# Constant construction moved beside the RWKV projection, a direct first expert gather, and filler matmuls in the MoE routing phase

A Trainium2 kernel in raw Bass, reviewed for correctness before it was run.

## The reference

~~~python
import math
import jax
import jax.numpy as jnp
from jax import lax
import numpy as np
D_MODEL = 1024
BATCH = 1
SEQ = 512
DEPTH = 2
N_A_LAYERS = DEPTH // 2
N_B_LAYERS = DEPTH - N_A_LAYERS
NORM_EPS = 1e-6
RWKV_HEAD = 64
RWKV_HEADS = D_MODEL // RWKV_HEAD
DECAY_LORA = max(32, int(round(1.8 * (D_MODEL ** 0.5) / 32)) * 32)
AAA_LORA = max(32, int(round(1.8 * (D_MODEL ** 0.5) / 32)) * 32)
GATE_LORA = max(32, int(round(0.6 * (D_MODEL ** 0.8) / 32)) * 32)
GN_EPS = RWKV_HEAD * 1e-5
N_SHIFT_MIX = 6
DIL_PATTERNS = ((128, 1), (512, 4), (2048, 16))
N_DIL_GROUPS = len(DIL_PATTERNS)
DIL_HEADS = 8
DIL_HEAD_DIM = 64
Q_WIDTH = N_DIL_GROUPS * DIL_HEADS * DIL_HEAD_DIM
ATTN_OUT_WIDTH = DIL_HEADS * DIL_HEAD_DIM
N_EXPERT_GROUPS = 4
EXPERTS_PER_GROUP = 4
N_EXPERTS = N_EXPERT_GROUPS * EXPERTS_PER_GROUP
TOP_K_INNER = 2
EXPERT_HIDDEN = D_MODEL // 2
kernel_name = "yoco_rwkv7_dilated_hmoe"
def rmsnorm(x, g):
    xf = x.astype(jnp.float32)
    y = xf * lax.rsqrt(jnp.mean(xf * xf, axis=-1, keepdims=True) + NORM_EPS)
    return y.astype(x.dtype) * g
def rwkv7_time_mix(x, mu, w_r, w_k, w_v, w0, w1, w2, a0, a1, a2, g1, g2,
                   k_k, k_a, r_k, ln_w, ln_b, w_o):
    bsz, seq, d = x.shape
    f32 = jnp.float32
    xx = jnp.pad(x, ((0, 0), (1, 0), (0, 0)))[:, :-1] - x
    xr, xw, xk, xv, xa, xg = [x + xx * mu[i] for i in range(N_SHIFT_MIX)]
    r = xr @ w_r
    k = xk @ w_k
    v = xv @ w_v
    w_log = -jax.nn.softplus(-(w0 + jnp.tanh(xw @ w1) @ w2)) - 0.5
    a = jax.nn.sigmoid(a0 + (xa @ a1) @ a2)
    g = jax.nn.sigmoid(xg @ g1) @ g2
    def heads(t):
        return t.astype(f32).reshape(bsz, seq, RWKV_HEADS, RWKV_HEAD)
    r, k, v, a, w_log = heads(r), heads(k), heads(v), heads(a), heads(w_log)
    k_k_h = k_k.astype(f32).reshape(RWKV_HEADS, RWKV_HEAD)
    k_a_h = k_a.astype(f32).reshape(RWKV_HEADS, RWKV_HEAD)
    kk = k * k_k_h
    kk = kk / jnp.maximum(jnp.sqrt(jnp.sum(kk * kk, axis=-1, keepdims=True)), 1e-12)
    k = k * (1.0 + (a - 1.0) * k_a_h)
    decay = jnp.exp(-jnp.exp(w_log))
    b = kk * a
    def step(state, inp):
        r_t, dec_t, k_t, v_t, kk_t, b_t = inp
        sa = jnp.einsum("bhvk,bhk->bhv", state, kk_t)
        state = (state * dec_t[:, :, None, :]
                 - sa[..., None] * b_t[:, :, None, :]
                 + v_t[..., None] * k_t[:, :, None, :])
        y_t = jnp.einsum("bhvk,bhk->bhv", state, r_t)
        return state, y_t
    tm = lambda t: jnp.moveaxis(t, 1, 0)
    state0 = jnp.zeros((bsz, RWKV_HEADS, RWKV_HEAD, RWKV_HEAD), f32)
    _, y = lax.scan(step, state0, (tm(r), tm(decay), tm(k), tm(v), tm(kk), tm(b)))
    y = jnp.moveaxis(y, 0, 1)
    mean = jnp.mean(y, axis=-1, keepdims=True)
    var = jnp.mean(jnp.square(y - mean), axis=-1, keepdims=True)
    y = ((y - mean) * lax.rsqrt(var + GN_EPS)).reshape(bsz, seq, d)
    y = y * ln_w.astype(f32) + ln_b.astype(f32)
    bonus = jnp.sum(r * k * r_k.astype(f32), axis=-1, keepdims=True) * v
    y = y + bonus.reshape(bsz, seq, d)
    return (y * g.astype(f32)).astype(x.dtype) @ w_o
def dilated_window_group(q, k, v, window, dilation):
    bsz, seq, nh, hd = q.shape
    n_keys = window // dilation
    span = dilation * n_keys
    s_pad = -(-seq // span) * span
    sub_len = s_pad // dilation
    n_blk = sub_len // n_keys
    scale = 1.0 / math.sqrt(hd)
    def to_sub(t):
        t = jnp.pad(t, ((0, 0), (0, s_pad - seq), (0, 0), (0, 0)))
        t = jnp.moveaxis(t.reshape(bsz, sub_len, dilation, nh, hd), 2, 1)
        return t.reshape(bsz, dilation, n_blk, n_keys, nh, hd)
    def with_prev(t):
        prev = jnp.pad(t, ((0, 0), (0, 0), (1, 0), (0, 0), (0, 0), (0, 0)))[:, :, :-1]
        return jnp.concatenate([prev, t], axis=3)
    qb = to_sub(q)
    kc = with_prev(to_sub(k))
    vc = with_prev(to_sub(v))
    s = jnp.einsum("brnqhd,brnkhd->brnhqk", qb, kc,
                   preferred_element_type=jnp.float32) * scale
    q_loc = jnp.arange(n_keys)[:, None]
    k_loc = jnp.arange(2 * n_keys)[None, :]
    band = (k_loc >= q_loc) & (k_loc <= q_loc + n_keys)
    not_before_start = (jnp.arange(n_blk)[:, None] > 0) | (jnp.arange(2 * n_keys)[None, :] >= n_keys)
    mask = band[None, :, :] & not_before_start[:, None, :]
    s = jnp.where(mask[None, None, :, None, :, :], s, jnp.finfo(jnp.float32).min)
    m = jnp.max(s, axis=-1, keepdims=True)
    p = jnp.exp(s - m)
    l = jnp.sum(p, axis=-1, keepdims=True)
    o = jnp.einsum("brnhqk,brnkhd->brnqhd", p / l, vc.astype(jnp.float32))
    lse = (m + jnp.log(l))[..., 0]
    o = jnp.moveaxis(o.reshape(bsz, dilation, sub_len, nh, hd), 1, 2)
    o = o.reshape(bsz, s_pad, nh, hd)[:, :seq]
    lse = jnp.transpose(lse, (0, 1, 2, 4, 3)).reshape(bsz, dilation, sub_len, nh)
    lse = jnp.moveaxis(lse, 1, 2).reshape(bsz, s_pad, nh)[:, :seq]
    return o, lse
def dilated_attention(xn, k_sh, v_sh, w_q, w_o):
    bsz, seq, _ = xn.shape
    q = (xn @ w_q).reshape(bsz, seq, N_DIL_GROUPS, DIL_HEADS, DIL_HEAD_DIM)
    outs, lses = [], []
    for gi, (window, dilation) in enumerate(DIL_PATTERNS):
        o, lse = dilated_window_group(q[:, :, gi], k_sh[:, :, gi], v_sh[:, :, gi], window, dilation)
        outs.append(o)
        lses.append(lse)
    alpha = jax.nn.softmax(jnp.stack(lses, axis=0), axis=0)
    o = jnp.sum(alpha[..., None] * jnp.stack(outs, axis=0), axis=0)
    return o.reshape(bsz, seq, ATTN_OUT_WIDTH).astype(xn.dtype) @ w_o
def hier_moe(x, w_grp, b_grp, w_exp, b_exp, w_gate, w_up, w_down):
    f32 = jnp.float32
    bsz, seq, d = x.shape
    t = x.reshape(bsz * seq, d)
    n_tok = t.shape[0]
    grp_logits = (t @ w_grp).astype(f32) + b_grp.astype(f32)
    grp_prob = jax.nn.softmax(grp_logits, axis=-1)
    grp = jnp.argmax(grp_logits, axis=-1)
    p_grp = jnp.take_along_axis(grp_prob, grp[:, None], axis=-1)
    exp_logits = ((t @ w_exp).astype(f32) + b_exp.astype(f32)).reshape(
        n_tok, N_EXPERT_GROUPS, EXPERTS_PER_GROUP)
    sel = jnp.take_along_axis(exp_logits, grp[:, None, None], axis=1)[:, 0]
    top_v, top_i = lax.top_k(sel, TOP_K_INNER)
    top_w = jax.nn.softmax(top_v, axis=-1)
    within = jnp.sum(jax.nn.one_hot(top_i, EXPERTS_PER_GROUP, dtype=f32) * top_w[..., None], axis=1)
    gate = (jax.nn.one_hot(grp, N_EXPERT_GROUPS, dtype=f32)[:, :, None]
            * within[:, None, :] * p_grp[:, :, None]).reshape(n_tok, N_EXPERTS).astype(x.dtype)
    y = jnp.zeros_like(t)
    for e in range(N_EXPERTS):
        hdn = jax.nn.silu(t @ w_gate[e]) * (t @ w_up[e])
        y = y + gate[:, e:e + 1] * (hdn @ w_down[e])
    return y.reshape(bsz, seq, d)
def setup_inputs(seed: int = 0) -> dict:
    key = jax.random.key(seed)
    ks = iter(jax.random.split(key, 64))
    f32 = jnp.float32
    D = D_MODEL
    def nrm(shape, scale):
        return jax.random.normal(next(ks), shape, f32) * scale
    def unif(shape, lo, hi):
        return jax.random.uniform(next(ks), shape, f32, minval=lo, maxval=hi)
    NA, NB = N_A_LAYERS, N_B_LAYERS
    F = EXPERT_HIDDEN
    return {
        "x": nrm((BATCH, SEQ, D), 1.0),
        "norm_mix_g": 1.0 + nrm((DEPTH, D), 0.02),
        "norm_ffn_g": 1.0 + nrm((DEPTH, D), 0.02),
        "rwkv_mu": unif((NA, N_SHIFT_MIX, D), 0.0, 1.0),
        "rwkv_w_r": nrm((NA, D, D), D ** -0.5),
        "rwkv_w_k": nrm((NA, D, D), D ** -0.5),
        "rwkv_w_v": nrm((NA, D, D), D ** -0.5),
        "rwkv_w0": unif((NA, D), -4.0, 1.0),
        "rwkv_w1": nrm((NA, D, DECAY_LORA), D ** -0.5),
        "rwkv_w2": nrm((NA, DECAY_LORA, D), 0.1 * DECAY_LORA ** -0.5),
        "rwkv_a0": nrm((NA, D), 0.1),
        "rwkv_a1": nrm((NA, D, AAA_LORA), D ** -0.5),
        "rwkv_a2": nrm((NA, AAA_LORA, D), 0.1 * AAA_LORA ** -0.5),
        "rwkv_g1": nrm((NA, D, GATE_LORA), D ** -0.5),
        "rwkv_g2": nrm((NA, GATE_LORA, D), GATE_LORA ** -0.5),
        "rwkv_k_k": 0.85 + nrm((NA, D), 0.02),
        "rwkv_k_a": 1.0 + nrm((NA, D), 0.02),
        "rwkv_r_k": nrm((NA, RWKV_HEADS, RWKV_HEAD), 0.1),
        "rwkv_ln_w": 1.0 + nrm((NA, D), 0.02),
        "rwkv_ln_b": nrm((NA, D), 0.02),
        "rwkv_w_o": nrm((NA, D, D), D ** -0.5),
        "kv_norm_g": 1.0 + nrm((D,), 0.02),
        "w_kv": nrm((D, 2 * Q_WIDTH), D ** -0.5),
        "attn_w_q": nrm((NB, D, Q_WIDTH), D ** -0.5),
        "attn_w_o": nrm((NB, ATTN_OUT_WIDTH, D), ATTN_OUT_WIDTH ** -0.5),
        "moe_w_grp": nrm((DEPTH, D, N_EXPERT_GROUPS), D ** -0.5),
        "moe_b_grp": nrm((DEPTH, N_EXPERT_GROUPS), 0.01),
        "moe_w_exp": nrm((DEPTH, D, N_EXPERTS), D ** -0.5),
        "moe_b_exp": nrm((DEPTH, N_EXPERTS), 0.01),
        "moe_w_gate": nrm((DEPTH, N_EXPERTS, D, F), D ** -0.5),
        "moe_w_up": nrm((DEPTH, N_EXPERTS, D, F), D ** -0.5),
        "moe_w_down": nrm((DEPTH, N_EXPERTS, F, D), F ** -0.5),
        "final_norm_g": 1.0 + nrm((D,), 0.02),
    }
def reference(x, norm_mix_g, norm_ffn_g, rwkv_mu, rwkv_w_r, rwkv_w_k, rwkv_w_v,
              rwkv_w0, rwkv_w1, rwkv_w2, rwkv_a0, rwkv_a1, rwkv_a2, rwkv_g1, rwkv_g2,
              rwkv_k_k, rwkv_k_a, rwkv_r_k, rwkv_ln_w, rwkv_ln_b, rwkv_w_o,
              kv_norm_g, w_kv, attn_w_q, attn_w_o,
              moe_w_grp, moe_b_grp, moe_w_exp, moe_b_exp, moe_w_gate, moe_w_up, moe_w_down,
              final_norm_g):
    bsz, seq, _ = x.shape
    h = x
    k_sh = None
    v_sh = None
    for layer in range(DEPTH):
        xn = rmsnorm(h, norm_mix_g[layer])
        if layer < N_A_LAYERS:
            i = layer
            h = h + rwkv7_time_mix(xn, rwkv_mu[i], rwkv_w_r[i], rwkv_w_k[i], rwkv_w_v[i],
                                   rwkv_w0[i], rwkv_w1[i], rwkv_w2[i],
                                   rwkv_a0[i], rwkv_a1[i], rwkv_a2[i],
                                   rwkv_g1[i], rwkv_g2[i], rwkv_k_k[i], rwkv_k_a[i],
                                   rwkv_r_k[i], rwkv_ln_w[i], rwkv_ln_b[i], rwkv_w_o[i])
        else:
            i = layer - N_A_LAYERS
            h = h + dilated_attention(xn, k_sh, v_sh, attn_w_q[i], attn_w_o[i])
        h = h + hier_moe(rmsnorm(h, norm_ffn_g[layer]), moe_w_grp[layer], moe_b_grp[layer],
                         moe_w_exp[layer], moe_b_exp[layer], moe_w_gate[layer],
                         moe_w_up[layer], moe_w_down[layer])
        if layer == N_A_LAYERS - 1:
            kv = rmsnorm(h, kv_norm_g) @ w_kv
            k_sh = kv[..., :Q_WIDTH].reshape(bsz, seq, N_DIL_GROUPS, DIL_HEADS, DIL_HEAD_DIM)
            v_sh = kv[..., Q_WIDTH:].reshape(bsz, seq, N_DIL_GROUPS, DIL_HEADS, DIL_HEAD_DIM)
    return rmsnorm(h, final_norm_g)
_drawn_inputs = setup_inputs
def setup_inputs(seed=0):
    import zlib
    import numpy as np
    out = dict(_drawn_inputs(seed))
    spreads = {}
    factors = {'rwkv_w1': 4.179,
     'rwkv_w2': 4.622,
     'rwkv_k_k': 3.472,
     'rwkv_k_a': 2.738,
     'kv_norm_g': 8.0,
     'moe_b_grp': 3.224,
     'moe_b_exp': 3.411,
     'final_norm_g': 2.738}
    for name, (base, spread) in spreads.items():
        noise = np.random.default_rng([zlib.crc32(name.encode()), seed]).standard_normal(out[name].shape)
        drawn = base * np.exp(spread * noise) if base else spread * noise
        out[name] = jnp.asarray(drawn.astype(out[name].dtype))
    for name, factor in factors.items():
        out[name] = (out[name] * factor).astype(out[name].dtype)
    return out
~~~

## The kernel before

This version passed the check below.

Parts that the change does not touch are left out, as marked.

~~~python
import concourse.bass as bass
from concourse import mybir
from contextlib import ExitStack
fp32 = mybir.dt.float32
i32 = mybir.dt.int32
fp32r = mybir.dt.float32r
ALU = mybir.AluOpType
ACT = mybir.ActivationFunctionType
AX = mybir.AxisListType
P = 128
T = 512
D = 1024
J = T // P
KT = D // P
HD = 64
H = D // HD
LORA = 64
GLORA = 160
C = 64
NC = T // C
SLAB = 4096
NORM_EPS = 1e-6
GN_EPS = HD * 1e-5
DECAY = float(-(2.718281828459045 ** -0.5))
MU, W0, A0, KK_, KA_, RK_, GMIX, GFFN, GKV = 0, 48, 56, 64, 72, 80, 88, 104, 120
class Chain:
# ... lines 27 to 32 left out
    def wait(self):
        self.eng.wait_ge(self.sem, self.base + self.n)
    def link(self, ins):
        self.inc(ins)
        self.wait()
    def enter(self, i, per):
        self.before, self.per = self.base + self.n, per
        self.base, self.n = i * per + self.before, 0
    def leave(self, times):
        assert self.n == self.per, f"{self.n} signals an iteration, not {self.per}"
        self.base, self.n = self.before + times * self.per, 0
# ... lines 44 to 47 left out
def router_load(sp, g, io, layer):
    rows = lambda x: io[x][layer].rearrange("(k p) n -> p k n", p=P)
    sp.dma_start(g["gain"][:, :], io["norm_ffn_g"][layer:layer + 1, :].to_broadcast([P, D])).then_inc(g["moe_in"], 16)
    sp.dma_start(g["wr"][:, :, 0:4], rows("moe_w_grp")).then_inc(g["moe_in"], 16)
    sp.dma_start(g["wr"][:, :, 4:20], rows("moe_w_exp")).then_inc(g["moe_in"], 16)
    sp.dma_start(g["br"][:, 0:4], io["moe_b_grp"][layer:layer + 1, :].to_broadcast([P, 4])).then_inc(g["moe_in"], 16)
    sp.dma_start(g["br"][:, 4:20], io["moe_b_exp"][layer:layer + 1, :].to_broadcast([P, 16])).then_inc(g["moe_in"], 16)
class Scope(ExitStack):
    def __init__(self, nc, stage):
        super().__init__()
        self.nc, self.stage, self.sems = nc, stage + "_", []
        self.callback(self.clear)
    def clear(self):
        if self.sems:
            self.nc.clear_and_free_semaphores(self.sems)
            self.nc.all_engine_barrier()
    def sb(self, name, shape, dt=fp32):
        return self.enter_context(self.nc.sbuf_tensor(self.stage + name, shape, dt))
    def ps(self, name, shape, dt=fp32):
        return self.enter_context(self.nc.psum_tensor(self.stage + name, shape, dt))
    def sem(self, name):
        self.sems.append(self.nc.alloc_semaphore(self.stage + name))
        return self.sems[-1]
def rwkv_project(nc, io, g, rw):
    with Scope(nc, "project") as s:
        xT = s.sb("xT", [P, KT, T + 1])
        xx = s.sb("xx", [P, KT, T])
        xm = s.sb("xm", [P, KT, T])
        xtemp = s.sb("xtemp", [P, 2, T])
        xhi, xlo = (s.sb(n, [P, KT, T], fp32r) for n in ["xhi", "xlo"])
        raw = [g["h"][:, 2 * i:2 * i + 2, :].rearrange("p a b -> p (a b)").rearrange("p (k n) -> p k n", k=4) for i in range(2)]
        whi = [s.sb(f"whi{i}", [P, 4, 512], fp32r) for i in range(2)]
        wlo = [s.sb(f"wlo{i}", [P, 4, 512], fp32r) for i in range(2)]
        lh = g["gain"][:, :].rearrange("p (a b) -> p a b", a=2)
        parrow = s.sb("parrow", [P, P])
        ss = s.sb("ss", [P, J])
        rstd = s.sb("rstd", [P, J])
        r, k, w, a = rw["r"], rw["k"], rw["w"], rw["a"]
        flat = lambda t: t[:, :, :].rearrange("p a b -> p (a b)")
# ... lines 87 to 114 left out
        ORDER = "vkr"
# ... lines 116 to 132 left out
                act.wait_ge(temp_ok, KT * q + kt + 1)
                nc.scalar.activation(xhi[:, kt, :], xtemp[:, kt % 2, :], ACT.Copy).then_inc(xh_ok, 1)
        def x_lo(dve, q, half):
            mu = MU + KT * dict(order)[ORDER[q]]
            def mix(kt):
                if KT * q + kt >= 2:
                    dve.wait_ge(xl_ok, KT * q + kt - 1)
                nc.vector.scalar_tensor_tensor(out=xtemp[:, kt % 2, :], in0=xx[:, kt, :], scalar=g["par"][:, mu + kt:mu + kt + 1],
                                               in1=xT[:, kt, 1:T + 1], op0=ALU.mult, op1=ALU.add).then_inc(temp_ok, 1)
            mix(4 * half)
            for kt in range(4 * half, 4 * half + 4):
                if kt < 4 * half + 3:
                    mix(kt + 1)
                dve.wait_ge(xh_ok, KT * q + kt + 1)
                nc.vector.tensor_tensor(xlo[:, kt, :], xtemp[:, kt % 2, :], xhi[:, kt, :].bitcast(fp32), ALU.subtract).then_inc(xl_ok, 1)
        block = s.enter_context(nc.Block())
        @block.sync
        def _(sp):
            sp.dma_start(xtok, io["x"].rearrange("b (j p) d -> p (b j) d", p=P)).then_inc(x_in, 16)
            rows = [(MU, io["rwkv_mu"].rearrange("a m (k c) -> (a m k) c", c=P)), (W0, io["rwkv_w0"].rearrange("a (k c) -> (a k) c", c=P)),
                    (A0, io["rwkv_a0"].rearrange("a (k c) -> (a k) c", c=P)), (KK_, io["rwkv_k_k"].rearrange("a (k c) -> (a k) c", c=P)),
                    (KA_, io["rwkv_k_a"].rearrange("a (k c) -> (a k) c", c=P)),
                    (RK_, io["rwkv_r_k"].rearrange("a (k b) c -> (a k) (b c)", b=2)),
                    (GMIX, io["norm_mix_g"].rearrange("a (k c) -> (a k) c", c=P)),
                    (GFFN, io["norm_ffn_g"].rearrange("a (k c) -> (a k) c", c=P)),
                    (GKV, io["kv_norm_g"].rearrange("(k c) -> k c", c=P))]
            for at, src in rows:
                sp.dma_start(parrow[at:at + src.shape[0], :], src).then_inc(par_in, 16)
            sp.wait_ge(tr, KT)
            sp.dma_start(g1, io["rwkv_g1"][0].rearrange("(k p) n -> p k n", p=P)).then_inc(lora_g, 16)
            sp.dma_start(g2[:, 0, :], io["rwkv_g2"][0, 0:P, :]).then_inc(lora_g, 16)
            sp.dma_start(g2[0:GLORA - P, 1, :], io["rwkv_g2"][0, P:GLORA, :]).then_inc(lora_g, 16)
# ... lines 165 to 189 left out
        def _(pe):
            pe.wait_ge(par_in, 16 * 9)
            nc.tensor.transpose(bank[7][:, 0:P], parrow[:, :], g["ident"][:, :]).then_inc(par_tr, 1)
            pe.wait_ge(par_ok, 1)
            for j in range(J):
# ... lines 195 to 207 left out
            for i, (name, mu) in enumerate(order):
# ... lines 209 to 214 left out
                if name == "g":
# ... lines 216 to 225 left out
                    for j in range(J):
                        for half in range(2):
                            b = begin(u)
                            nc.tensor.matmul(b[:, :], lh[:, 0, P * j:P * j + P], g2[:, 0, 512 * half:512 * half + 512], start=True, stop=False)
                            nc.tensor.matmul(b[:, :], lh[0:GLORA - P, 1, P * j:P * j + P], g2[0:GLORA - P, 1, 512 * half:512 * half + 512],
                                             start=False, stop=True).then_inc(unit, 1)
                            u += 1
                elif name in ORDER:
# ... lines 234 to 254 left out
                elif name in "wa":
# ... lines 256 to 266 left out
                    for m in range(KT):
                        b = begin(u)
                        nc.tensor.matmul(b[:, :], l2[:, P * m:P * m + P], hid, start=True, stop=True).then_inc(unit, 1)
                        u += 1
        def share(who, name, lo, hi):
# ... lines 272 to 300 left out
        def _(act):
            act.wait_ge(x_in, 16)
            for j in range(J):
                nc.scalar.activation(xx[:, 0:2, :].rearrange("p a b -> p (a b)"), xtok[:, j, :], ACT.Square, accum_out=ss[:, j:j + 1]).then_inc(sumsq, 1)
                act.wait_ge(sumsq, j + 1)
            nc.scalar.activation(ss[:, :], ss[:, :], ACT.Sqrt, scale=1.0 / D, bias=g["eps"][:, 0:1]).then_inc(rms, 1)
            act.wait_ge(par_ok, 1)
            for kt in range(0, KT, 2):
# ... lines 309 to 336 left out
        def _(dve):
# ... lines 338 to 343 left out
            for j in range(J):
                nc.vector.tensor_scalar(xhat[:, j, :], xtok[:, j, :], rstd[:, j:j + 1], None, ALU.mult).then_inc(xhat_ok, 1)
            dve.wait_ge(par_ok, 1)
            for kt in range(1, KT, 2):
                dve.wait_ge(tr, kt + 1)
                nc.vector.tensor_scalar(xT[:, kt, 1:T + 1], bank[kt][:, :], g["par"][:, GMIX + kt:GMIX + kt + 1], None, ALU.mult).then_inc(ev_t, 1)
            dve.wait_ge(ev_t, KT)
            dve.wait_ge(zero_ok, 1)
# ... lines 352 to 385 left out
def rwkv_operands(nc, io, g, rw):
    with Scope(nc, "operands") as s:
# ... lines 388 to 405 left out
        def _(dve):
# ... lines 407 to 412 left out
            for i in range(2):
                nc.vector.tensor_scalar(hsel[:, :, i], par[:, RK_:RK_ + KT], g["blockones"][:, HD * i:HD * i + 1], None, ALU.mult).then_inc(small, 1)
            for m in range(KT):
                nc.vector.tensor_scalar(n[:, m, :], k[:, m, :], par[:, KK_ + m:KK_ + m + 1], None, ALU.mult).then_inc(n_ok, 1)
            ch.wait()
            for m in range(KT):
# ... lines 419 to 436 left out
        def _(pool):
            ch = Chain(pool, pool_order)
            nc.gpsimd.memset(g["gain"][:, :], 0.0).then_inc(zero_ok, 1)
            for m, pattern, per_partition in ((of_head[:, :, :], [[P, KT], [-HD, H]], 1), (to_head[:, :, :], [[P, KT], [1, P]], -HD)):
                ch.link(nc.gpsimd.memset(m, 1.0))
                ch.link(nc.gpsimd.affine_select(out=m, in_=m, compare_op=ALU.is_ge, fill=0.0, base=0, pattern=pattern, channel_multiplier=per_partition))
                nc.gpsimd.affine_select(out=m, in_=m, compare_op=ALU.is_ge, fill=0.0, base=HD - 1, pattern=[[-a, b] for a, b in pattern],
                                        channel_multiplier=-per_partition).then_inc(sel_ok, 1)
            for m in range(KT):
                pool.wait_ge(cs_ok, m + 1)
# ... lines 447 to 471 left out
        def _(pe):
# ... lines 473 to 478 left out
            for m in range(KT):
                nc.tensor.matmul(bank[m][:, :], to_head[:, m, :], norms[:, :], start=True, stop=True).then_inc(spread_ok, 1)
            pe.wait_ge(small, 3)
            pe.wait_ge(nn_ok, 1)
# ... lines 483 to 487 left out
def rwkv_chunks(nc, io, g, rw):
    GP = 4
    with Scope(nc, "chunks") as s:
# ... lines 491 to 493 left out
        AR = [three(tf[:, 0:1536]), three(tf[:, 1536:3072]), s.sb("ar2", [P, KT, 3, C])]
        BK = tf[:, 3072:4096].rearrange("p (m x t) -> p m x t", m=KT, x=2)
        hf = g["h"][:, :, :].rearrange("p a b -> p (a b)")
        NB = [three(hf[:, 1536 * i:1536 * i + 1536]) for i in range(2)]
        V = [hf[:, 3072 + 512 * i:3584 + 512 * i].rearrange("p (m v) -> p m v", m=KT) for i in range(2)]
        KS = [s.sb(f"ks{i}", [P, KT, 2, C]) for i in range(2)]
        BT = [s.sb(f"bt{i}", [P, KT, HD]) for i in range(2)]
        KTR = [s.sb(f"kt{i}", [P, KT, HD]) for i in range(2)]
# ... lines 502 to 505 left out
        PER = {"setup": 1, "ar_ok": 3, "bk_ok": 2, "q0_ok": 3, "dec_ok": 1,
# ... lines 507 to 848 left out
def rwkv_finish(nc, io, g, rw):
    h = g["h"]
    with Scope(nc, "finish") as s:
# ... lines 852 to 880 left out
        def _(dve):
            dve.wait_ge(y_in, 16)
            ch = Chain(dve, order)
            for j in range(J):
                nc.vector.tensor_reduce(out=mu[:, j, :], in_=split(y, j), axis=AX.X, op=ALU.add).then_inc(mu_ok, 1)
            for j in range(J):
                dve.wait_ge(mu_ok, j + 1)
                ch.link(nc.vector.tensor_scalar(mu[:, j, :], mu[:, j, :], 1.0 / HD, None, ALU.mult))
                nc.vector.tensor_tensor(split(y, j), split(y, j), wide(mu, j), ALU.subtract).then_inc(cent_ok, 1)
            for j in range(J):
                dve.wait_ge(sq_ok, j + 1)
                nc.vector.tensor_reduce(out=var[:, j, :], in_=split(sq, j), axis=AX.X, op=ALU.add).then_inc(var_ok, 1)
            for j in range(J):
                dve.wait_ge(root_ok, j + 1)
# ... lines 895 to 919 left out
        def _(act):
# ... lines 921 to 923 left out
            for j in range(J):
                act.wait_ge(var_ok, j + 1)
                nc.scalar.activation(var[:, j, :], var[:, j, :], ACT.Sqrt, scale=1.0 / HD, bias=g["eps"][:, 1:2]).then_inc(root_ok, 1)
            for kt in range(0, KT, 2):
                act.wait_ge(tr, kt + 1)
# ... lines 929 to 947 left out
def moe(nc, io, g, layer):
    h, bank = g["h"], g["bank"]
    NE, NG, EG = 16, 4, 4
    FH = D // 2
    SPLITS = 4
    PIECE = 2048
    with Scope(nc, f"moe{layer}") as s:
# ... lines 955 to 972 left out
        v4 = [s.sb(f"v4_{i}", [P, J]) for i in range(10)]
        v16 = [s.sb(f"v16_{i}", [P, J, 4]) for i in range(7)]
        v64 = [s.sb(f"v64_{i}", [P, J, NG, EG]) for i in range(5)]
        rank = s.sb("rank", [P, J, NE])
        msum = s.sb("msum", [P, NE])
        posf = s.sb("posf", [P, 2, J])
        pos = s.sb("pos", [P, 2, J], i32)
        first_place, later = s.sb("first_place", [P, 2, J]), s.sb("later", [P, 2, J])
        wgt = s.sb("wgt", [P, 2, J])
        place = s.sb("place", [P, 2, J])
        mtok = s.sb("mtok", [P, 2, J, NE])
        idx = s.sb("idx", [P, NE * J], i32)
        idxf = s.sb("idxf", [P, NE * J])
        outf = s.sb("outf", [P, NE * J])
        slot = s.sb("slot", [P, NE * J])
        slot_ok = s.sem("slot_ok")
        outidx = s.sb("outidx", [P, NE * J], i32)
        idxcol = s.sb("idxcol", [P, 1], i32)
        outcol = s.sb("outcol", [P, 1], i32)
        most = s.sb("most", [P, 2])
        most_in = v16[6][:, :, :].rearrange("p a b -> p (a b)")
        mosti = s.sb("mosti", [P, 1], i32)
        squared, rms, rstd_ok, xhat_ok, xn_ok, xn_st, tr, ev_a, ev_d, lg_done, order = map(
            s.sem, ["squared", "rms", "rstd_ok", "xhat_ok", "xn_ok", "xn_st", "tr", "ev_a", "ev_d", "lg_done", "order"])
        gs_ok, eg_ok, d_ok, e2_ok, ms_ok, rank_done, pos_ok, mtok_ok, hot_ok, idx_mm, idx_ok, late_hot, late_mm = map(
            s.sem, ["gs_ok", "eg_ok", "d_ok", "e2_ok", "ms_ok", "rank_done", "pos_ok", "mtok_ok", "hot_ok", "idx_mm", "idx_ok", "late_hot", "late_mm"])
        comb_in = [s.sem(f"comb_in{i}") for i in range(J)]
        comb_ok, turn, pe_turn, xg_zero, out_ok = map(s.sem, ["comb_ok", "turn", "pe_turn", "xg_zero", "out_ok"])
        side = lambda b: slice(64 * b, 64 * b + 64)
        def loop_sems(tag):
            r = {x: s.sem(tag + x) for x in ["hi_ok", "split_ok", "piece_used", "xt_done", "xh_ok", "xl_ok", "sg_ok", "hid_ok", "ht_done", "hh_ok", "hl_ok",
                                             "y_ok", "col_ok", "oc_ok", "xg_in", "y_st", "y_free"]}
            r["lead"] = 2 if tag else SPLITS
# ... lines 1006 to 1014 left out
        PAR = 80 * (layer + 1)
        def one_hot(out, places, k):
            return nc.vector.tensor_tensor(out, g["iota"][:, :].rearrange("p (x r) -> p x r", x=1).to_broadcast([P, J, P]),
                                           places[:, k, :].rearrange("p (j x) -> p j x", x=1).to_broadcast([P, J, P]), ALU.is_equal)
        def token_list(out, rows):
            for k in range(2):
                for j in range(J):
# ... lines 1022 to 1047 left out
        def pe_tokens(pe, m, c):
            pe.wait_ge(m["xg_in"], c * 16 + 16)
            pe.wait_ge(m["xl_ok"], c * 2 + 1)
            pe.sem_inc(pe_turn, 1)
            for kt in range(KT):
                for b in range(2):
                    ins = nc.tensor.transpose(bank[b][:, 64 * kt:64 * kt + 64], xg[side(b), P * kt:P * kt + P], g["ident"][side(b), side(b)])
            ins.then_inc(m["xt_done"], 1)
        def pe_hidden(pe, m, c):
            pe.wait_ge(m["hid_ok"], c + 2)
# ... lines 1058 to 1077 left out
        def act_tokens(act, m, c, x):
            act.wait_ge(m["xt_done"], c + 2)
            for b in range(2):
                nc.scalar.activation(xhi[x][:, :, side(b)], bank[b][:, :].rearrange("p (k t) -> p k t", k=KT), ACT.Copy).then_inc(m["xh_ok"], 1)
# ... lines 1082 to 1109 left out
        def store_output(pool, m, col, c):
            nc.gpsimd.tensor_copy(outcol[:, :], outidx[:, bass.ds(col, 1)]).then_inc(m["oc_ok"], 1)
            pool.wait_ge(m["oc_ok"], c + 2)
            pool.wait_ge(m["y_ok"], c * 2 + 3)
            pool.sem_inc(turn, 1)
            pool.indirect_dma_start(out_dram, bass.IndirectOffsetOnAxis(ap=outcol[:, :], axis=0), yo[:, :], None,
                                    bounds_check=NE * T - 1, oob_is_err=False).then_inc(m["y_st"], 16)
            pool.wait_ge(m["y_st"], c * 16 + 16)
            pool.sem_inc(m["y_free"], 1)
# ... lines 1119 to 1160 left out
        def _(pool):
            start(pool, main, ["col_ok", "oc_ok"])
            nc.gpsimd.memset(xg[:, :], 0.0).then_inc(xg_zero, 1)
            nc.gpsimd.iota(outidx[:, :], pattern=[[P, NE * J]], base=0, channel_multiplier=1).then_inc(slot_ok, 1)
            pool.wait_ge(slot_ok, 1)
            nc.gpsimd.tensor_copy(slot[:, :], outidx[:, :]).then_inc(slot_ok, 1)
            pool.wait_ge(ms_ok, 1)
            for k in range(2):
                nc.gpsimd.tensor_tensor(mtok[:, k, :, :], v64[1 + k][:, :, :, :].rearrange("p j g e -> p j (g e)"),
                                        g["tokless"][:, :].rearrange("p (j x) -> p j x", x=1).to_broadcast([P, J, NE]), ALU.mult).then_inc(mtok_ok, 1)
            pool.wait_ge(idx_ok, 1)
            pool.wait_ge(xn_st, 16)
            def fetch(m, col, c):
                pool.wait_ge(m["xt_done"], c + 1)
                nc.gpsimd.tensor_copy(idxcol[:, :], idx[:, bass.ds(col, 1)]).then_inc(m["col_ok"], 1)
                pool.wait_ge(m["col_ok"], c + 2)
                pool.sem_inc(turn, 1)
                pool.indirect_dma_start(xg[:, :], None, xn_dram, bass.IndirectOffsetOnAxis(ap=idxcol[:, :], axis=0),
                                        bounds_check=T - 1, oob_is_err=False).then_inc(m["xg_in"], 16)
            pool.wait_ge(xg_zero, 1)
            for e in range(3):
                fetch(main, e, e)
            pool.wait_ge(out_ok, 1)
            with pool.Fori(3, NE) as e:
                fetch(main, e, e)
                store_output(pool, main, e - 3, e - 3)
            for e in range(NE - 3, NE):
                store_output(pool, main, e, e)
            pool.wait_ge(pos_ok, 2)
            with overflow(pool):
                start(pool, more, ["col_ok", "oc_ok"])
                pool.wait_ge(main["xt_done"], NE + 1)
                pool.wait_ge(idx_ok, 2)
                pool.wait_ge(out_ok, 2)
                def further_round(e, b, c):
                    fetch(more, b * NE + e, c)
# ... lines 1197 to 1199 left out
            with overflow(pool):
                pool.wait_ge(more["y_st"], 16 * NE * (J - 1))
            def outputs(rows):
                for j in range(J):
                    for k in range(2):
                        dst = (xn if k == 0 else xnT2)[:, j, :]
                        pool.indirect_dma_start(dst, None, rows, bass.IndirectOffsetOnAxis(ap=pos[:, k, j:j + 1], axis=0)).then_inc(comb_in[j], 16)
            with overflow(pool):
                outputs(out_dram)
# ... lines 1209 to 1213 left out
        def _(act):
            start(act, main, ["hi_ok", "xh_ok", "sg_ok", "hh_ok", "y_ok", "y_free"])
            nc.scalar.activation(ss[:, :], g["ss"][:, :], ACT.Sqrt, scale=1.0 / D, bias=g["eps"][:, 0:1]).then_inc(rms, 1)
            act.wait_ge(xn_ok, J)
            act.dma_start(xn_dram.rearrange("(p j) d -> p j d", j=J), xn[:, :, :]).then_inc(xn_st, 16)
            for kt in range(0, KT, 2):
                act.wait_ge(tr, kt + 1)
# ... lines 1221 to 1267 left out
        def _(dve):
# ... lines 1269 to 1279 left out
            V = nc.vector
# ... lines 1281 to 1314 left out
            flat = lambda t: t[:, :, :, :].rearrange("p j g e -> p j (g e)")
            V.tensor_reduce(out=msum[:, :], in_=flat(M).rearrange("p j n -> p n j"), axis=AX.X, op=ALU.add).then_inc(ms_ok, 1)
            dve.wait_ge(eg_ok, 1)
            reduce(psum[:, :], v16[0][:, :, :], ALU.add)
# ... lines 1319 to 1323 left out
            def places(lo, hi):
                ch.link(V.tensor_scalar(idxf[:, lo:hi], bank[7][:, lo:hi], float(T), None, ALU.add))
                V.tensor_copy(idx[:, lo:hi], idxf[:, lo:hi]).then_inc(idx_ok, 1)
            def output_rows(lo, hi):
                dve.wait_ge(slot_ok, 2)
                ch.link(V.tensor_scalar(outf[:, lo:hi], idxf[:, lo:hi], float(T), float(NE * T), ALU.is_ge, ALU.mult))
                tt(outf[:, lo:hi], outf[:, lo:hi], slot[:, lo:hi], ALU.add)
                V.tensor_copy(outidx[:, lo:hi], outf[:, lo:hi]).then_inc(out_ok, 1)
            dve.wait_ge(rank_done, 1)
            ch.link(V.tensor_copy(rank[:, 0, :], bank[7][:, 64:64 + NE]))
            V.tensor_copy(most_in, bank[7][:, 64 + NE:64 + 2 * NE])
            for j in range(1, J):
                tt(rank[:, j, :], rank[:, j - 1, :], flat(M)[:, j - 1, :], ALU.add)
            for k, Mk in enumerate([M1, M2]):
                tt(v64[4][:, :, :, :].rearrange("p j g e -> p j (g e)"), flat(Mk), rank[:, :, :], ALU.mult)
                reduce(posf[:, k, :], flat(v64[4]), ALU.add)
                one_hot(hot[:, k, :, :], posf, k).then_inc(hot_ok, 1)
            dve.wait_ge(idx_mm, 1)
            places(0, NE)
            for k in range(2):
                split_lo(dve, main, *piece(0, 0, k)[:2])
            dve_tokens(dve, main, 0, 0)
            for k in range(2, SPLITS):
                split_lo(dve, main, *piece(0, 0, k)[:2])
            output_rows(0, NE)
            for k, Mk in enumerate([M1, M2]):
                tt(flat(v64[4]), flat(Mk), g["base16"][:, :].rearrange("p (x n) -> p x n", x=1).to_broadcast([P, J, NE]), ALU.mult)
                reduce(first_place[:, k, :], flat(v64[4]), ALU.add)
            for b in range(1, J):
                ch.link(V.tensor_scalar(later[:, :, :], posf[:, :, :], float(P * b), float(NE * P - P), ALU.is_ge, ALU.mult))
                tt(first_place[:, :, :], first_place[:, :, :], later[:, :, :], ALU.add)
            tt(place[:, :, :], posf[:, :, :], first_place[:, :, :], ALU.add)
            V.tensor_copy(pos[:, :, :], place[:, :, :]).then_inc(pos_ok, 1)
            reduce(most[:, 0:1], most_in, ALU.max)
            V.tensor_copy(mosti[:, :], most[:, 0:1]).then_inc(pos_ok, 1)
# ... lines 1359 to 1396 left out
                    dve_tokens(dve, more, c, 0)
                    for k in range(6):
                        split_lo(dve, more, c * 6 + k, k)
                    dve_up(dve, more, c, c * 6 + 3)
                    dve_hidden(dve, more, c)
                each_further(dve, further_round)
            for j in range(J):
                dve.wait_ge(comb_in[j], 32)
                for k in range(2):
                    src = (xn if k == 0 else xnT2)[:, j, :]
                    V.scalar_tensor_tensor(out=h[:, j, :], in0=src, scalar=wgt[:, k, j:j + 1], in1=h[:, j, :], op0=ALU.mult, op1=ALU.add).then_inc(comb_ok, 1)
                    dve.wait_ge(comb_ok, 2 * j + k + 1)
        @block.tensor
        def _(pe):
            start(pe, main, ["piece_used", "xt_done", "ht_done"])
            for j in range(J):
                pe.wait_ge(xn_ok, j + 1)
                for kt in range(KT):
                    ins = nc.tensor.transpose(bank[kt][:, P * j:P * j + P], xn[:, j, P * kt:P * kt + P], g["ident"][:, :])
                    if j == J - 1:
                        ins.then_inc(tr, 1)
            pe.wait_ge(par_in, PAR)
            for kt in range(KT):
                pe.wait_ge(ev_d if kt % 2 else ev_a, kt // 2 + 1)
                c = 32 * (kt % 4)
                last = nc.tensor.matmul(bank[0][c:c + 32, :], wr[:, kt, :], xnT[:, kt, :], start=kt < 4, stop=kt >= 4)
            last.then_inc(lgT_done, 1)
            pe.wait_ge(lgT_ok, 1)
            for j in range(J):
                ins = nc.tensor.matmul(bank[1][:, (NG + NE) * j:(NG + NE) * (j + 1)], lgT[:, P * j:P * j + P], g["quarters"][:, :], start=True, stop=True)
            ins.then_inc(lg_done, 1)
            pe.wait_ge(ms_ok, 1)
            nc.tensor.matmul(bank[7][:, 64:64 + NE], g["upper"][:, :], msum[:, :], start=True, stop=True)
            nc.tensor.matmul(bank[7][:, 64 + NE:64 + 2 * NE], g["ones"][:, :], msum[:, :], start=True, stop=True).then_inc(rank_done, 1)
            pe.wait_ge(mtok_ok, 2)
            pe.wait_ge(hot_ok, 2)
            token_list(bank[7][:, 0:NE], hot).then_inc(idx_mm, 1)
            pe_tokens(pe, main, 0)
            def round_(e, x):
                first, last = (isinstance(e, int) and e == v for v in (0, NE - 1))
                k = iter(range(6))
                at = lambda: piece(e, x, next(k))[:2]
                pe_gate(pe, main, e, x, 0, *at())
                if not first:
                    pe_hidden(pe, main, e - 1)
                pe_gate(pe, main, e, x, 1, *at())
                if not first:
                    for half in range(2):
                        pe_down(pe, main, e - 1, half, *at())
                if not last:
                    pe_tokens(pe, main, e + 1)
                for half in range(2):
                    pe_up(pe, main, e, x, half, *at())
# ... lines 1450 to 1469 left out
def attention(nc, io, g):
    h, bank = g["h"], g["bank"]
    G, AH = 3, 8
    W = AH * HD
    SCALE = HD ** -0.5
    FAR = -1.0e30
    with Scope(nc, "attn") as s:
# ... lines 1477 to 1502 left out
        NU = len(units)
        BESIDE = 3
        NPROJ = 12 * G
        pieces = [(gi, kind, kh) for gi in range(G) for kind in range(3) for kh in range(2)]
        NP = len(pieces)
# ... lines 1508 to 1535 left out
        with nc.sbuf_tensor("attn_xhi", [P, KT, T], fp32r) as xhi, nc.sbuf_tensor("attn_xlo", [P, KT, T], fp32r) as xlo:
# ... lines 1537 to 1566 left out
        def _(pool):
# ... lines 1568 to 1571 left out
            ch.link(nc.gpsimd.memset(residue[:, :], 0.0))
            def keep(m, op, fill, base, pattern, per_partition):
                ch.link(nc.gpsimd.affine_select(out=m, in_=m, compare_op=op, fill=fill, base=base, pattern=pattern, channel_multiplier=per_partition))
            m0 = mask[0][:, :, :].rearrange("p j (i k) -> p j i k", i=J)
# ... lines 1576 to 1581 left out
            nc.gpsimd.affine_select(out=r4, in_=r4, compare_op=ALU.not_equal, fill=1.0, base=0, pattern=[[0, P // 4], [-1, 4]],
                                    channel_multiplier=1).then_inc(mask_ok, 1)
            pool.wait_ge(w_ok, 1)
            for gi in range(G):
# ... lines 1586 to 1590 left out
        def _(act):
            nc.scalar.activation(ss[:, :], g["ss"][:, :], ACT.Sqrt, scale=1.0 / D, bias=g["eps"][:, 0:1]).then_inc(rms, 1)
            split_hi(act, 0)
            for kt in range(KT):
# ... lines 1595 to 1639 left out
        def _(dve):
            V = nc.vector
# ... lines 1642 to 1644 left out
            for j in range(J):
                V.tensor_scalar(xhat[:, j, :], h[:, j, :], rstd[:, j:j + 1], None, ALU.mult).then_inc(xhat_ok, 1)
            split_lo(dve, 0)
            for kt in range(KT):
# ... lines 1649 to 1651 left out
            def output(u):
                gi, hh, js = units[u]
                dve.wait_ge(o_done, u + 1)
                src = bank[7][:, 0:HD * len(js)].rearrange("p (j v) -> p j v", j=len(js))
                V.tensor_copy(oacc[gi][:, js[0]:js[0] + len(js), HD * hh:HD * hh + HD], src).then_inc(o_ev, 1)
            def attend(u):
                gi, hh, js = units[u]
# ... lines 1659 to 1662 left out
                if gi == 0:
                    V.scalar_tensor_tensor(out=sm[u % 2], in0=scores[:, :], scalar=SCALE, in1=mask[0][:, js[0], :], op0=ALU.mult, op1=ALU.add).then_inc(sm_ok, 1)
                    dve.wait_ge(sm_ok, u + 1)
                    V.tensor_reduce(out=negm[:, gi, js[0], hh:hh + 1], in_=sm[u % 2], axis=AX.X, op=ALU.max, negate=True).then_inc(max_ok, 1)
                else:
                    v3 = lambda x: x.rearrange("p (j t) -> p j t", j=J)
                    V.scalar_tensor_tensor(out=v3(sm[u % 2]), in0=v3(scores[:, :]), scalar=SCALE,
                                           in1=mask[gi][:, :].rearrange("p (x t) -> p x t", x=1).to_broadcast([P, J, P]), op0=ALU.mult, op1=ALU.add).then_inc(sm_ok, 1)
                    dve.wait_ge(sm_ok, u + 1)
                    V.tensor_reduce(out=negm[:, gi, :, hh], in_=v3(sm[u % 2]), axis=AX.X, op=ALU.max, negate=True).then_inc(max_ok, 1)
                if u >= 2:
                    output(u - 2)
# ... lines 1675 to 1734 left out
        def _(pe):
# ... lines 1736 to 1806 left out
            pe.wait_ge(ev_d, NPROJ // 2)
            nc.tensor.matmul(bank[0][:, 0:P], residue[:, :], residue[:, :], start=True, stop=True).then_inc(res_mm, 1)
            for u in range(AH * (J + 1), NU):
                attend(u)
# ... lines 1811 to 1830 left out
def final_norm(nc, io, g, out):
    h = g["h"]
    with Scope(nc, "final") as s:
# ... lines 1834 to 1844 left out
        def _(act):
            nc.scalar.activation(ss[:, :], g["ss"][:, :], ACT.Sqrt, scale=1.0 / D, bias=g["eps"][:, 0:1]).then_inc(rms, 1)
        @block.vector
        def _(dve):
# ... lines 1849 to 1854 left out
_EXTRA = 0
def build(nc, io, out):
    top = Scope(nc, "all")
    with top:
        g = {
            "ident": top.sb("ident", [P, P]), "par": top.sb("par", [P, P]), "eps": top.sb("eps", [P, 2]),
            "blockones": top.sb("blockones", [P, P]), "chmask": top.sb("chmask", [P, P]), "upper": top.sb("upper", [P, P]), "ones": top.sb("ones", [P, P]), "h": top.sb("h", [P, J, D]),
            "ident2": top.sb("ident2", [P, C]), "down4": top.sb("down4", [P, 4]), "base16": top.sb("base16", [P, 16]), "tokless": top.sb("tokless", [P, J]), "ints": top.sb("ints", [P, P], i32), "lowmask": top.sb("lowmask", [P, C]), "bonus": top.sb("bonus", [P, J, H]), "ss": top.sb("ss", [P, J]),
            "gain": top.sb("gain", [P, D]), "wr": top.sb("wr", [P, KT, 32]), "br": top.sb("br", [P, 20]), "iota": top.sb("iota", [P, P]), "quarters": top.sb("quarters", [P, 20]),
            "moe_in": top.sem("moe_in"),
            "bank": [top.ps(f"bank{i}", [P, 512]) for i in range(8)],
            "ready": top.sem("constants_ready"),
        }
        io["g_dram"] = nc.dram_tensor("g_dram", [T, D], fp32).ap()
        for i in range(2):
            io[f"xn_dram{i}"] = nc.dram_tensor(f"xn_dram{i}", [T, D], fp32).ap()
        io["out_dram"] = nc.dram_tensor("out_dram", [16 * T, D], fp32).ap()
        io["y_dram"] = nc.dram_tensor("y_dram", [T, D], fp32).ap()
        io["v_dram"] = nc.dram_tensor("v_dram", [T, D], fp32).ap()
        with nc.Block() as block:
            @block.gpsimd
            def _(pool):
                ch = Chain(pool, g["ready"])
                ones = lambda name, v=1.0: ch.inc(nc.gpsimd.memset(g[name][:, :], v))
                ones("ident", 0.0)
                ones("blockones", 0.0)
                ch.inc(nc.gpsimd.memset(g["wr"][:, :, :], 0.0))
                for name in ["upper", "chmask", "lowmask", "ones"]:
                    ones(name)
                ch.inc(nc.gpsimd.memset(g["eps"][:, 0:1], NORM_EPS))
                ch.link(nc.gpsimd.memset(g["eps"][:, 1:2], GN_EPS))
                def keep(m, fill, op, base, step, per_partition):
                    ch.link(nc.gpsimd.affine_select(out=m, in_=m, compare_op=op, fill=fill, base=base,
                                                    pattern=[[step, m.shape[1]]], channel_multiplier=per_partition))
                for name, n, step, base, per_partition in (("down4", 4, -1, 4, 0), ("base16", 16, P, 0, 0), ("iota", P, 1, 0, 0), ("tokless", J, 1, -T, J)):
                    ch.link(nc.gpsimd.iota(g["ints"][:, 0:n], pattern=[[step, n]], base=base, channel_multiplier=per_partition))
                    ch.link(nc.gpsimd.tensor_copy(g[name][:, :], g["ints"][:, 0:n]))
                keep(g["ident"][:, :], 1.0, ALU.not_equal, 0, -1, 1)
                keep(g["upper"][:, :], 0.0, ALU.is_ge, -1, 1, -1)
                ch.link(nc.gpsimd.tensor_copy(g["quarters"][:, :], g["ident"][:, 0:20]))
                for c in range(32, P, 32):
                    ch.link(nc.gpsimd.tensor_tensor(g["quarters"][:, :], g["quarters"][:, :], g["ident"][:, c:c + 20], ALU.add))
                for rows, base in ((P, C), (C, 0)):
                    for x in range(2):
                        keep(g["chmask"][0:rows, C * x:C * x + C], 0.0, ALU.is_ge, base - 1 + x, 1, -1)
                for i in range(2):
                    keep(g["lowmask"][HD * i:HD * i + HD, :], 0.0, ALU.is_ge, -1, -1, 1)
                for i in range(2):
                    ch.link(nc.gpsimd.tensor_copy(g["ident2"][HD * i:HD * i + HD, :], g["ident"][HD * i:HD * i + HD, HD * i:HD * i + HD]))
                    ch.link(nc.gpsimd.memset(g["blockones"][HD * i:HD * i + HD, HD * i:HD * i + HD], 1.0))
        with Scope(nc, "rwkv") as s:
            rw = {n: s.sb("rw_" + n, [P, KT, T]) for n in "rkwa"}
            rwkv_project(nc, io, g, rw)
            for x in ["n", "e1", "e2", "tmp"]:
                rw[x] = s.sb("rw_" + x, [P, KT, T])
            rwkv_operands(nc, io, g, rw)
            rwkv_chunks(nc, io, g, rw)
            rwkv_finish(nc, io, g, rw)
        if _STAGE >= 2:
            moe(nc, io, g, 0)
        if _STAGE >= 3:
            attention(nc, io, g)
        if _STAGE >= 4:
            moe(nc, io, g, 1)
            final_norm(nc, io, g, out)
# ... lines 1920 to 1927 left out
_STAGE = 4
_DUMP = "r"
_INS = ["x", "norm_mix_g", "norm_ffn_g", "rwkv_mu", "rwkv_w_r", "rwkv_w_k", "rwkv_w_v", "rwkv_w0", "rwkv_w1", "rwkv_w2",
# ... lines 1931 to 1933 left out
def kernel(**inputs):
# ... lines 1935 to 1940 left out
    for name in _INS:
        a = _np.ascontiguousarray(inputs[name])
        arrays[f"in_{name}_dram"] = a
        io[name] = nc.dram_tensor(f"in_{name}_dram", a.shape, _mybir.dt.from_np(a.dtype), kind="ExternalInput").ap()
    out = nc.dram_tensor("out_0_dram", (1, T, D), _mybir.dt.float32, kind="ExternalOutput").ap()
# ... lines 1946 to 1949 left out
~~~

## The change

The change shortens the start of the kernel: only `eps` and `ident` are built before the first projection, and the other constants are built on GpSimd while the projection runs. In the MoE stage the first gather takes its row indices straight from `idx[:, 0:1]`, skipping the copy into `idxcol`, and VectorE holds back its weight splitting until that gather has been issued. Filler matmuls into `bank[3]` keep TensorE active through the routing phase so that its clock stays up for the expert matmuls.

~~~diff
--- before.py
+++ after.py
@@ -67,8 +67,32 @@
         return self.enter_context(self.nc.psum_tensor(self.stage + name, shape, dt))
     def sem(self, name):
         self.sems.append(self.nc.alloc_semaphore(self.stage + name))
         return self.sems[-1]
+def constants(nc, pool, g, sem):
+    ch = Chain(pool, sem)
+    ch.inc(nc.gpsimd.memset(g["blockones"][:, :], 0.0))
+    ch.inc(nc.gpsimd.memset(g["wr"][:, :, :], 0.0))
+    for name in ["upper", "chmask", "lowmask", "ones"]:
+        ch.link(nc.gpsimd.memset(g[name][:, :], 1.0))
+    def keep(m, fill, op, base, step, per_partition):
+        ch.link(nc.gpsimd.affine_select(out=m, in_=m, compare_op=op, fill=fill, base=base,
+                                        pattern=[[step, m.shape[1]]], channel_multiplier=per_partition))
+    for name, n, step, base, per_partition in (("down4", 4, -1, 4, 0), ("base16", 16, P, 0, 0), ("iota", P, 1, 0, 0), ("tokless", J, 1, -T, J)):
+        ch.link(nc.gpsimd.iota(g["ints"][:, 0:n], pattern=[[step, n]], base=base, channel_multiplier=per_partition))
+        ch.link(nc.gpsimd.tensor_copy(g[name][:, :], g["ints"][:, 0:n]))
+    keep(g["upper"][:, :], 0.0, ALU.is_ge, -1, 1, -1)
+    ch.link(nc.gpsimd.tensor_copy(g["quarters"][:, :], g["ident"][:, 0:20]))
+    for c in range(32, P, 32):
+        ch.link(nc.gpsimd.tensor_tensor(g["quarters"][:, :], g["quarters"][:, :], g["ident"][:, c:c + 20], ALU.add))
+    for rows, base in ((P, C), (C, 0)):
+        for x in range(2):
+            keep(g["chmask"][0:rows, C * x:C * x + C], 0.0, ALU.is_ge, base - 1 + x, 1, -1)
+    for i in range(2):
+        keep(g["lowmask"][HD * i:HD * i + HD, :], 0.0, ALU.is_ge, -1, -1, 1)
+    for i in range(2):
+        ch.link(nc.gpsimd.tensor_copy(g["ident2"][HD * i:HD * i + HD, :], g["ident"][HD * i:HD * i + HD, HD * i:HD * i + HD]))
+        ch.link(nc.gpsimd.memset(g["blockones"][HD * i:HD * i + HD, HD * i:HD * i + HD], 1.0))
 def rwkv_project(nc, io, g, rw):
     with Scope(nc, "project") as s:
         xT = s.sb("xT", [P, KT, T + 1])
         xx = s.sb("xx", [P, KT, T])
@@ -144,9 +168,13 @@
                 if kt < 4 * half + 3:
                     mix(kt + 1)
                 dve.wait_ge(xh_ok, KT * q + kt + 1)
                 nc.vector.tensor_tensor(xlo[:, kt, :], xtemp[:, kt % 2, :], xhi[:, kt, :].bitcast(fp32), ALU.subtract).then_inc(xl_ok, 1)
+        built = s.sem("built")
         block = s.enter_context(nc.Block())
+        @block.gpsimd
+        def _(pool):
+            constants(nc, pool, g, built)
         @block.sync
         def _(sp):
             sp.dma_start(xtok, io["x"].rearrange("b (j p) d -> p (b j) d", p=P)).then_inc(x_in, 16)
             rows = [(MU, io["rwkv_mu"].rearrange("a m (k c) -> (a m k) c", c=P)), (W0, io["rwkv_w0"].rearrange("a (k c) -> (a k) c", c=P)),
@@ -984,9 +1012,9 @@
         idx = s.sb("idx", [P, NE * J], i32)
         idxf = s.sb("idxf", [P, NE * J])
         outf = s.sb("outf", [P, NE * J])
         slot = s.sb("slot", [P, NE * J])
-        slot_ok = s.sem("slot_ok")
+        slot_ok, first_sent = s.sem("slot_ok"), s.sem("first_sent")
         outidx = s.sb("outidx", [P, NE * J], i32)
         idxcol = s.sb("idxcol", [P, 1], i32)
         outcol = s.sb("outcol", [P, 1], i32)
         most = s.sb("most", [P, 2])
@@ -1177,9 +1205,14 @@
                 pool.sem_inc(turn, 1)
                 pool.indirect_dma_start(xg[:, :], None, xn_dram, bass.IndirectOffsetOnAxis(ap=idxcol[:, :], axis=0),
                                         bounds_check=T - 1, oob_is_err=False).then_inc(m["xg_in"], 16)
             pool.wait_ge(xg_zero, 1)
-            for e in range(3):
+            pool.wait_ge(main["xt_done"], 1)
+            pool.indirect_dma_start(xg[:, :], None, xn_dram, bass.IndirectOffsetOnAxis(ap=idx[:, 0:1], axis=0),
+                                    bounds_check=T - 1, oob_is_err=False).then_inc(main["xg_in"], 16)
+            pool.sem_inc(main["col_ok"], 1)
+            pool.sem_inc(first_sent, 1)
+            for e in range(1, 3):
                 fetch(main, e, e)
             pool.wait_ge(out_ok, 1)
             with pool.Fori(3, NE) as e:
                 fetch(main, e, e)
@@ -1339,8 +1372,9 @@
                 reduce(posf[:, k, :], flat(v64[4]), ALU.add)
                 one_hot(hot[:, k, :, :], posf, k).then_inc(hot_ok, 1)
             dve.wait_ge(idx_mm, 1)
             places(0, NE)
+            dve.wait_ge(first_sent, 1)
             for k in range(2):
                 split_lo(dve, main, *piece(0, 0, k)[:2])
             dve_tokens(dve, main, 0, 0)
             for k in range(2, SPLITS):
@@ -1408,8 +1442,12 @@
                     dve.wait_ge(comb_ok, 2 * j + k + 1)
         @block.tensor
         def _(pe):
             start(pe, main, ["piece_used", "xt_done", "ht_done"])
+            def keep_busy(times):
+                for _ in range(times):
+                    nc.tensor.matmul(bank[3][:, 0:P], g["ident"][:, :], g["ident"][:, :], start=True, stop=True)
+            keep_busy(4)
             for j in range(J):
                 pe.wait_ge(xn_ok, j + 1)
                 for kt in range(KT):
                     ins = nc.tensor.transpose(bank[kt][:, P * j:P * j + P], xn[:, j, P * kt:P * kt + P], g["ident"][:, :])
@@ -1424,14 +1462,17 @@
             pe.wait_ge(lgT_ok, 1)
             for j in range(J):
                 ins = nc.tensor.matmul(bank[1][:, (NG + NE) * j:(NG + NE) * (j + 1)], lgT[:, P * j:P * j + P], g["quarters"][:, :], start=True, stop=True)
             ins.then_inc(lg_done, 1)
+            keep_busy(12)
             pe.wait_ge(ms_ok, 1)
             nc.tensor.matmul(bank[7][:, 64:64 + NE], g["upper"][:, :], msum[:, :], start=True, stop=True)
             nc.tensor.matmul(bank[7][:, 64 + NE:64 + 2 * NE], g["ones"][:, :], msum[:, :], start=True, stop=True).then_inc(rank_done, 1)
+            keep_busy(8)
             pe.wait_ge(mtok_ok, 2)
             pe.wait_ge(hot_ok, 2)
             token_list(bank[7][:, 0:NE], hot).then_inc(idx_mm, 1)
+            keep_busy(16)
             pe_tokens(pe, main, 0)
             def round_(e, x):
                 first, last = (isinstance(e, int) and e == v for v in (0, NE - 1))
                 k = iter(range(6))
@@ -1874,35 +1915,13 @@
         with nc.Block() as block:
             @block.gpsimd
             def _(pool):
                 ch = Chain(pool, g["ready"])
-                ones = lambda name, v=1.0: ch.inc(nc.gpsimd.memset(g[name][:, :], v))
-                ones("ident", 0.0)
-                ones("blockones", 0.0)
-                ch.inc(nc.gpsimd.memset(g["wr"][:, :, :], 0.0))
-                for name in ["upper", "chmask", "lowmask", "ones"]:
-                    ones(name)
                 ch.inc(nc.gpsimd.memset(g["eps"][:, 0:1], NORM_EPS))
-                ch.link(nc.gpsimd.memset(g["eps"][:, 1:2], GN_EPS))
-                def keep(m, fill, op, base, step, per_partition):
-                    ch.link(nc.gpsimd.affine_select(out=m, in_=m, compare_op=op, fill=fill, base=base,
-                                                    pattern=[[step, m.shape[1]]], channel_multiplier=per_partition))
-                for name, n, step, base, per_partition in (("down4", 4, -1, 4, 0), ("base16", 16, P, 0, 0), ("iota", P, 1, 0, 0), ("tokless", J, 1, -T, J)):
-                    ch.link(nc.gpsimd.iota(g["ints"][:, 0:n], pattern=[[step, n]], base=base, channel_multiplier=per_partition))
-                    ch.link(nc.gpsimd.tensor_copy(g[name][:, :], g["ints"][:, 0:n]))
-                keep(g["ident"][:, :], 1.0, ALU.not_equal, 0, -1, 1)
-                keep(g["upper"][:, :], 0.0, ALU.is_ge, -1, 1, -1)
-                ch.link(nc.gpsimd.tensor_copy(g["quarters"][:, :], g["ident"][:, 0:20]))
-                for c in range(32, P, 32):
-                    ch.link(nc.gpsimd.tensor_tensor(g["quarters"][:, :], g["quarters"][:, :], g["ident"][:, c:c + 20], ALU.add))
-                for rows, base in ((P, C), (C, 0)):
-                    for x in range(2):
-                        keep(g["chmask"][0:rows, C * x:C * x + C], 0.0, ALU.is_ge, base - 1 + x, 1, -1)
-                for i in range(2):
-                    keep(g["lowmask"][HD * i:HD * i + HD, :], 0.0, ALU.is_ge, -1, -1, 1)
-                for i in range(2):
-                    ch.link(nc.gpsimd.tensor_copy(g["ident2"][HD * i:HD * i + HD, :], g["ident"][HD * i:HD * i + HD, HD * i:HD * i + HD]))
-                    ch.link(nc.gpsimd.memset(g["blockones"][HD * i:HD * i + HD, HD * i:HD * i + HD], 1.0))
+                ch.inc(nc.gpsimd.memset(g["eps"][:, 1:2], GN_EPS))
+                ch.link(nc.gpsimd.memset(g["ident"][:, :], 0.0))
+                nc.gpsimd.affine_select(out=g["ident"][:, :], in_=g["ident"][:, :], compare_op=ALU.not_equal, fill=1.0, base=0,
+                                        pattern=[[-1, P]], channel_multiplier=1)
         with Scope(nc, "rwkv") as s:
             rw = {n: s.sb("rw_" + n, [P, KT, T]) for n in "rkwa"}
             rwkv_project(nc, io, g, rw)
             for x in ["n", "e1", "e2", "tmp"]:
~~~

## The check

The check is the build for the chip, then a run in the instruction-level simulator with its race detector on. The run must end, and the outputs must be finite and agree with the reference within bounds. The ways it can end:

A. it passes
B. a data race: two accesses to the same memory (SBUF, PSUM or DRAM) that nothing orders, a PSUM bank conflict among them
C. a semaphore race: a wait that different increments can meet, or an increment or clear that is not ordered with a wait and can change what the wait sees
D. deadlock or hang: instructions wait on each other for ever, whether the build finds the cycle, the simulator stops, or the run times out
E. NaN or inf turns up in an output or on the way
F. wrong values: finite, but they differ from the reference by more than the check allows
G. a read of memory that was never written or still holds another tile's data, or an access out of bounds
H. the build refuses the kernel: no space, an operand or instruction that the hardware rules do not allow, or a check of the builder such as low-precision accumulation
I. the chip stops the program with an error

## The review, before the run

**Constants beside the projection.** The first block now writes only `eps` and `ident`. The two `eps` memsets and the `ident` memset bring `ready` to 3. `ch.link` waits for that 3 before the in-place `affine_select`, so the select reads finished zeros.

The select itself carries no increment. PE in the projection is ordered after it only by the end of the block. The kernel already needs that end to complete outstanding work, because `Scope.clear` clears semaphores straight after a block exits.

Inside `constants`, `blockones` and `wr` give 2 counts, and the first linked memset waits for 3. Everything after that is linked, including each reuse of `ints` and the four `chmask` selects. `built` is a new semaphore owned by the project scope, so its count starts fresh.

Visible projection code reads `ident`, `eps`, `par`, `gain` and `h`, and `constants` writes none of these. The first visible reader of a moved constant is `blockones` in `rwkv_operands`, one block later. `wr` is zeroed here. `router_load` also fills `gain`, which the projection uses as `lh` and the operands stage zeroes, so that load must come later. No SBUF is added.

**First gather.** `start(pool, main, ["col_ok", "oc_ok"])` supplies one count each, which matches the `c + 2` waits.
- `col_ok`: `sem_inc` makes it 2, the copy in `fetch(main, 1, 1)` makes it 3, and that call waits for 3.
- `xg_in`: 16 after the first gather, and `pe_tokens(0)` waits for 16.
- `xt_done`: the new code waits for 1, as `fetch(0)` did. Fetch 1 still waits for 2, so `xg` is not overwritten before its transposes finish.
- The `xg` memset is ordered by `xg_zero`, `xn_dram` by `xn_st`, and the write of `idx` by `idx_ok`.
- Any later overflow lists belong beyond column NE and do not touch column 0.
- `idx[:, 0:1]` as an offset has the same form as `pos[:, k, j:j + 1]` in `outputs`. The bounds check is unchanged.

**The dropped `turn` increment.** `fetch` runs `pool.sem_inc(turn, 1)` and the replacement does not. A hidden wait on an exact `turn` count would hang. However, `turn` is raised before the DMA, by both fetches and stores, always straight after waits. `pe_turn` has the same form on PE. That looks like an instruction to carry the waits, not a signal to another engine. This is the place that deserves the least trust.

**`first_sent`.** It gets one increment and one wait per layer. VectorE waits after `places(0, NE)` has raised `idx_ok`. Pool's remaining needs are `xn_st` (ACT, after `xn_ok`), `xg_zero` (Pool itself) and the initial `xt_done`. None of them depends on VectorE work after the wait, so there is no cycle.

**Filler matmuls in `bank[3]`.**
- `keep_busy(4)` follows the previous stage's barrier and precedes the transposes on the same in-order engine.
- Before `keep_busy(12)`, PE has waited for every `ev_a`/`ev_d` count. For kt = 3 that is `ev_d >= 2`, so VectorE has finished reading `bank[3]`.
- The batches of 8 and 16 come before `pe_tokens(0)` and before any gate matmul, so no reader of `bank[3]` is pending.
- Routing results live in banks 0, 1 and 7. `start=True` in bank 3 clears only that bank's written-bits, and no group is open there.
- `lg_done`, `rank_done` and `idx_mm` stay attached to their original producers.
- The output is 128 columns, within a bank, and both operands are the finished `ident`.

**Numerics.** The constants' formulas are the same, the filler results are never used, and the gather fetches the same rows. No new NaN source or unwritten read appears.

The remaining doubts are the hidden uses of `turn`, a possible existing GpSimd body in the project block, and the unsignalled `ident` select.

A 0.86, B 0.05, C 0.02, D 0.03, E 0.005, F 0.01, G 0.01, H 0.01, I 0.005

Forecast: A

## The result

The version passed the check. It also gave the right result on a Trainium2 chip.

## Which parts matter

Each of these was run through the same check:

- the change without its part at lines 1181 to 1343 (from `for e in range(3):`) of the kernel before: passed the check
- the change without its part at lines 1434 to 1904 (from `pe_tokens(pe, main, 0)`) of the kernel before: passed the check

## Why

**The unsignalled `ident` select.** The shortened first block ends with an `affine_select` on `g["ident"][:, :]` that increments nothing. Its input is safe: two `eps` increments and the linked memset bring `ready` to 3, and `link` waits for 3.

Its first printed reader on PE in the next block does not wait for Pool. PE waits only for `pe.wait_ge(par_in, 16 * 9)` before transposing with `g["ident"]`. Only the end of the first `nc.Block()` stands between the two. The race detector accepted that, and the chip gave the right result. Building `ident` inside the projection block without a semaphore would have left that transpose unordered (not run).

**The moved constants.** Inside `constants`, the two `inc` calls and then the links make every in-place `affine_select` wait for the step before it, and every reuse of `g["ints"]` too. Using `inc` for the `iota` would have left no semaphore wait between it and the `tensor_copy` that reads `ints` (not run).

The left-out range from `pe_tokens(pe, main, 0)` takes in the last filler batch and, by its line numbers, the shortened first block. That run therefore appears to build the constants early and again during the projection, and it passed. So the check found no projection reader that rewriting them there disturbs. That they are ready in time when built only there rests on the full version's pass.

**The first gather.** The replacement keeps the `col_ok` and `xg_in` counts that `fetch(main, 0, 0)` produced:
- `pool.sem_inc(main["col_ok"], 1)` raises `col_ok` to 2, given one initial count from `start`. The copy in fetch 1 makes it 3, and that fetch waits for 1 + 2 = 3. Without the `sem_inc`, Pool would wait there for ever (not run).
- `xg_in` reaches 16, which `pe_tokens(pe, main, 0)` needs. Fetch 1 waits for `xt_done` 2, so `xg` is not overwritten before its transposes.
- The gather reads `idx[:, 0:1]` in place, after `pool.wait_ge(idx_ok, 1)`. The only printed write of that column is `places(0, NE)`. Fetch 1 overwrites `idxcol`, which this gather does not use.

The run without the range from `for e in range(3):` passed, so both forms pass the check. The missing `pool.sem_inc(turn, 1)` stalls nothing, since the full version ran to the end.

**`first_sent`.** In VectorE's order, `places(0, NE)` raises `idx_ok`, and then comes `dve.wait_ge(first_sent, 1)`. In Pool's order, the wait on `idx_ok` precedes the gather and then `pool.sem_inc(first_sent, 1)`. Had the VectorE wait stood above `places`, Pool would wait for `idx_ok` while VectorE waited for `first_sent` (not run). The increment says that the gather was issued, not that its data landed; PE uses `xg_in` for the data. The run without this part dropped the direct gather and this wait together, so it does not isolate the wait.

**Fillers in `bank[3]`.** The first batch precedes the transposes on the same engine. Before the batch of 12, PE has waited for all the `ev_a` and `ev_d` counts of its `kt` loop, which by their pattern mark the evacuation of the transposed banks, bank 3 among them; the evacuation itself is not printed. The Trainium skill's page "PSUM — Partial Sum Buffer" says that a matmul starting a group clears the written-bits of its whole bank in the quadrants it writes. The routing results sit in banks 0, 1 and 7, out of reach. Fillers in `bank[7]` at columns 0 to 127, placed after `rank_done`, could have overwritten the rank results before VectorE had read them (not run).

**Not settled.** The runs do not isolate the first three filler batches. The code that later uses `bank[3]` is not printed.

## On a chip

This version also gave the right result on the chip, so correctness there rests on that run. Neither result gives a time: the Trainium skill's page "TensorE: Matmul & The Clock Gate" ties the clock to a window of about 3.4 µs of activity, and nothing shown tells whether the fillers keep it up or whether the early gather saves time.

## The review in hindsight

The review was right. The deciding step was counting the replaced fetch against its neighbours: "`sem_inc` makes it 2, the copy in `fetch(main, 1, 1)` makes it 3, and that call waits for 3", together with placing VectorE's new wait "after `places(0, NE)` has raised `idx_ok`". Those two lines close the likeliest hangs.

For the fillers, it matched bank 3 to the `ev_d` waits instead of assuming that an unused result is harmless. It gave `turn` the least trust; the completed run shows that dropping one increment stalls nothing.

One small gap remains: the claim that `first_sent` forms no cycle did not say whether correctness needs the wait at all. The printed code suggests that it does not, since the gather writes `xg` and the one printed reader of `xg` is PE's transpose, which waits for `xg_in`. No run isolates the wait.

## What to carry to other kernels

When a call is replaced by a shorter inline form, list every semaphore the call raised and either reproduce each count or show that no wait needs it. When initialisation moves into a later block, check each reader in that block separately and find what orders the last unsignalled write. Filler matmuls write a real PSUM bank, so check that its readers are done and that no accumulation group is open there at every place they are inserted.
